# Software pipelining of the indexer, attention, spatial-mix and gate-transpose steps that run beside the main matmuls

A Trainium2 kernel in Tile, reviewed for correctness before it was run.

## The reference

~~~python
import math
import jax, jax.numpy as jnp
from jax import lax
import numpy as np
D_MODEL = 4096
BATCH = 1
SEQ = 256
DEPTH = 1
MIX_WIDTH = D_MODEL
W_A = MIX_WIDTH // 2
W_B = MIX_WIDTH - W_A
CHUNK = 128
A_HEADS = 16
A_HEAD_DIM = W_A // A_HEADS
HEAD_DIM = 128
B_HEADS = W_B // HEAD_DIM
B_KV_HEADS = 4
B_GROUP = B_HEADS // B_KV_HEADS
IDX_HEADS = 32
IDX_DIM = 128
TOPK_MAX = 256
Q_BLOCK = 128
NUM_BUCKETS = 32
MAX_DISTANCE = 128
EPS = 1e-6
NEG = -1e30
IN_SPLITS = (W_A, W_A, W_A,
             W_B, B_KV_HEADS * HEAD_DIM, B_KV_HEADS * HEAD_DIM, W_B,
             IDX_HEADS * IDX_DIM, IDX_DIM, IDX_HEADS)
N_IN = sum(IN_SPLITS)
kernel_name = "hybrid_gmlp_dsa_adaln_layer"
def rms_norm(x, g):
    xf = x.astype(jnp.float32)
    y = xf * lax.rsqrt(jnp.mean(xf * xf, axis=-1, keepdims=True) + EPS)
    return (y * g.astype(jnp.float32)).astype(x.dtype)
def layer_norm(x, g, b):
    xf = x.astype(jnp.float32)
    mu = jnp.mean(xf, axis=-1, keepdims=True)
    var = jnp.mean(jnp.square(xf - mu), axis=-1, keepdims=True)
    y = (xf - mu) * lax.rsqrt(var + EPS)
    return (y * g.astype(jnp.float32) + b.astype(jnp.float32)).astype(x.dtype)
def t5_bucket(dist):
    max_exact = NUM_BUCKETS // 2
    n = jnp.maximum(dist, 0)
    nf = jnp.maximum(n, 1).astype(jnp.float32)
    large = max_exact + (jnp.log(nf / max_exact) / math.log(MAX_DISTANCE / max_exact)
                         * (NUM_BUCKETS - max_exact)).astype(jnp.int32)
    large = jnp.minimum(large, NUM_BUCKETS - 1)
    return jnp.where(n < max_exact, n, large)
def chunked_sgu(u, v, ln_v_g, ln_v_b, w_s, b_s):
    B, S, _ = u.shape
    u = jax.nn.gelu(u)
    v = layer_norm(jax.nn.gelu(v), ln_v_g, ln_v_b)
    n_chunks = S // CHUNK
    v = v.reshape(B, n_chunks, CHUNK, A_HEADS, A_HEAD_DIM)
    u = u.reshape(B, n_chunks, CHUNK, A_HEADS, A_HEAD_DIM)
    ws = w_s * jnp.tril(jnp.ones((CHUNK, CHUNK), w_s.dtype))[None]
    sp = jnp.einsum('hts,bnshc->bnthc', ws, v) + b_s.T[None, None, :, :, None]
    return (u * sp).reshape(B, S, W_A)
def sparse_attention(q, k, v, q_idx, k_idx, w_idx, rel_bias, k_sel):
    B, S = q.shape[:2]
    n_blocks = S // Q_BLOCK
    s_pos = jnp.arange(S)
    qg = q.reshape(B, S, B_KV_HEADS, B_GROUP, HEAD_DIM)
    gather = jax.vmap(lambda seq, ids: seq[ids])
    k_idx32 = k_idx.astype(jnp.float32)
    def block(i):
        t0 = i * Q_BLOCK
        qb = lax.dynamic_slice_in_dim(qg, t0, Q_BLOCK, axis=1)
        qib = lax.dynamic_slice_in_dim(q_idx, t0, Q_BLOCK, axis=1)
        wib = lax.dynamic_slice_in_dim(w_idx, t0, Q_BLOCK, axis=1)
        t_pos = t0 + jnp.arange(Q_BLOCK)
        dots = jnp.einsum('bqhd,bsd->bqhs', qib.astype(jnp.float32), k_idx32)
        score = jnp.einsum('bqh,bqhs->bqs', wib.astype(jnp.float32), jax.nn.relu(dots))
        causal = s_pos[None, :] <= t_pos[:, None]
        score = jnp.where(causal[None], score, -jnp.inf)
        _, sel = lax.top_k(score, k_sel)
        valid = sel <= t_pos[None, :, None]
        ks = gather(k, sel)
        vs = gather(v, sel)
        logits = jnp.einsum('bqgrd,bqkgd->bqgrk', qb, ks).astype(jnp.float32) * (HEAD_DIM ** -0.5)
        bias = rel_bias[t5_bucket(t_pos[None, :, None] - sel)].astype(jnp.float32)
        bias = bias.reshape(B, Q_BLOCK, k_sel, B_KV_HEADS, B_GROUP).transpose(0, 1, 3, 4, 2)
        logits = jnp.where(valid[:, :, None, None, :], logits + bias, NEG)
        p = jax.nn.softmax(logits, axis=-1).astype(vs.dtype)
        o = jnp.einsum('bqgrk,bqkgd->bqgrd', p, vs)
        return o.reshape(B, Q_BLOCK, W_B)
    out = lax.map(block, jnp.arange(n_blocks))
    return out.transpose(1, 0, 2, 3).reshape(B, S, W_B)
def hybrid_layer(x, c, w_ada, b_ada, norm_g, w_in, ln_v_g, ln_v_b, w_s, b_s,
                 q_norm_g, k_norm_g, out_norm_a_g, out_norm_b_g, w_out, rel_bias, k_sel):
    B, S, D = x.shape
    mod = jax.nn.silu(c) @ w_ada + b_ada
    shift, scale, gate = jnp.split(mod, 3, axis=-1)
    h = rms_norm(x, norm_g) * (1 + scale[:, None, :]) + shift[:, None, :]
    z = h @ w_in
    offs = np.cumsum(IN_SPLITS)[:-1].tolist()
    uA, vA, gA, qB, kB, vB, gB, qI, kI, wI = jnp.split(z, offs, axis=-1)
    yA = chunked_sgu(uA, vA, ln_v_g, ln_v_b, w_s, b_s)
    q = rms_norm(qB.reshape(B, S, B_HEADS, HEAD_DIM), q_norm_g)
    k = rms_norm(kB.reshape(B, S, B_KV_HEADS, HEAD_DIM), k_norm_g)
    v = vB.reshape(B, S, B_KV_HEADS, HEAD_DIM)
    q_idx = qI.reshape(B, S, IDX_HEADS, IDX_DIM)
    w_idx = wI * (IDX_HEADS ** -0.5 * IDX_DIM ** -0.5)
    yB = sparse_attention(q, k, v, q_idx, kI, w_idx, rel_bias, k_sel)
    yA = rms_norm(yA, out_norm_a_g) * jax.nn.silu(gA)
    yB = rms_norm(yB, out_norm_b_g) * jax.nn.silu(gB)
    y = jnp.concatenate([yA, yB], axis=-1) @ w_out
    return x + gate[:, None, :] * y
def setup_inputs(seed: int = 0) -> dict:
    key = jax.random.key(seed)
    ks = jax.random.split(key, 16)
    f = jnp.float32
    nrm = lambda k, shape: jax.random.normal(k, shape, f)
    return {
        "x": nrm(ks[0], (BATCH, SEQ, D_MODEL)),
        "c": nrm(ks[1], (BATCH, D_MODEL)),
        "w_ada": nrm(ks[2], (DEPTH, D_MODEL, 3 * D_MODEL)) * (0.5 * D_MODEL ** -0.5),
        "b_ada": nrm(ks[3], (DEPTH, 3 * D_MODEL)) * 0.01,
        "norm_g": 1.0 + 0.02 * nrm(ks[4], (DEPTH, D_MODEL)),
        "w_in": nrm(ks[5], (DEPTH, D_MODEL, N_IN)) * D_MODEL ** -0.5,
        "ln_v_g": 1.0 + 0.02 * nrm(ks[6], (DEPTH, W_A)),
        "ln_v_b": 0.02 * nrm(ks[7], (DEPTH, W_A)),
        "w_s": nrm(ks[8], (DEPTH, A_HEADS, CHUNK, CHUNK)) * (0.5 * CHUNK ** -0.5),
        "b_s": 1.0 + 0.1 * nrm(ks[9], (DEPTH, A_HEADS, CHUNK)),
        "q_norm_g": 1.0 + 0.02 * nrm(ks[10], (DEPTH, HEAD_DIM)),
        "k_norm_g": 1.0 + 0.02 * nrm(ks[11], (DEPTH, HEAD_DIM)),
        "rel_bias": 0.5 * nrm(ks[12], (NUM_BUCKETS, B_HEADS)),
        "out_norm_a_g": 1.0 + 0.02 * nrm(ks[13], (DEPTH, W_A)),
        "out_norm_b_g": 1.0 + 0.02 * nrm(ks[14], (DEPTH, W_B)),
        "w_out": nrm(ks[15], (DEPTH, MIX_WIDTH, D_MODEL)) * MIX_WIDTH ** -0.5,
    }
def reference(x, c, w_ada, b_ada, norm_g, w_in, ln_v_g, ln_v_b, w_s, b_s,
              q_norm_g, k_norm_g, rel_bias, out_norm_a_g, out_norm_b_g, w_out):
    k_sel = min(TOPK_MAX, x.shape[1] // 4)
    for l in range(DEPTH):
        x = hybrid_layer(x, c, w_ada[l], b_ada[l], norm_g[l], w_in[l], ln_v_g[l], ln_v_b[l],
                         w_s[l], b_s[l], q_norm_g[l], k_norm_g[l], out_norm_a_g[l],
                         out_norm_b_g[l], w_out[l], rel_bias, k_sel)
    return x
_first_inputs = setup_inputs
def setup_inputs(seed=0):
    import zlib
    import numpy as np
    out = dict(_first_inputs(seed))
    spreads = {}
    factors = {'b_ada': 4.719,
     'norm_g': 4.726,
     'ln_v_g': 8.0,
     'ln_v_b': 8.0,
     'b_s': 4.18,
     'q_norm_g': 8.0,
     'k_norm_g': 8.0,
     'out_norm_a_g': 8.0,
     'out_norm_b_g': 8.0}
    for name, (base, spread) in spreads.items():
        noise = np.random.default_rng([zlib.crc32(name.encode()), seed]).standard_normal(out[name].shape)
        drawn = base * np.exp(spread * noise) if base else spread * noise
        out[name] = __import__('jax').numpy.asarray(drawn.astype(out[name].dtype))
    for name, factor in factors.items():
        out[name] = (out[name] * factor).astype(out[name].dtype)
    return out
_narrow_inputs = setup_inputs
def setup_inputs(seed=0):
    out = dict(_narrow_inputs(seed))
    wider = {'ln_v_g': 8.08, 'ln_v_b': 8.59, 'out_norm_a_g': 4.43, 'out_norm_b_g': 4.47}
    for name, times in wider.items():
        mean = out[name].mean()
        out[name] = (mean + times * (out[name] - mean)).astype(out[name].dtype)
    return out
_drawn_inputs = setup_inputs
def setup_inputs(seed=0):
    import zlib
    import numpy as np
    out = dict(_drawn_inputs(seed))
    spreads = {}
    factors = {}
    for name, (base, spread) in spreads.items():
        noise = np.random.default_rng([zlib.crc32(name.encode()), seed]).standard_normal(out[name].shape)
        drawn = base * np.exp(spread * noise) if base else spread * noise
        out[name] = __import__('jax').numpy.asarray(drawn.astype(out[name].dtype))
    for name, factor in factors.items():
        out[name] = (out[name] * factor).astype(out[name].dtype)
    return out
~~~

## The kernel before

This version passed the check below.

~~~python
import math
from contextlib import ExitStack
import concourse.bass as bass
import concourse.tile as tile
from concourse import mybir
from concourse._compat import with_exitstack
from concourse.masks import make_identity
F32 = mybir.dt.float32
F32R = mybir.dt.float32r
AF = mybir.ActivationFunctionType
OP = mybir.AluOpType
AX = mybir.AxisListType
P = 128
NT = 2
D = 4096
KC = D // P
WA = 2048
WB = 2048
O_UA, O_VA, O_GA = 0, 2048, 4096
O_QB, O_KB, O_VB, O_GB = 6144, 8192, 8704, 9216
O_QI, O_KW = 11264, 15360
HEADS, KV, GROUP = 16, 4, 4
IDX_HEADS = 32
TOPK = 64
BUCKETS = 32
MAX_DIST = 128
NB = 384
EPS = 1e-6
FILL = -(2.0 ** 127)
MARK = -1.5 * (2.0 ** 127)
NEG = -1e30
BLOCKS = [2] * 16
WBUFS = 4
LEAD_1, LEAD = 4, 3
POOL_EARLY, POOL_REST = 400, 216
MIX_TILES = 10
ATTEND_TILES = 68
GATE_TILES, GATE_AFTER = 200, 35
@with_exitstack
def layer(ctx, tc, x, c, w_ada, b_ada, norm_g, w_in, ln_v_g, ln_v_b, w_s, b_s, q_norm_g,
          k_norm_g, rel_bias, out_norm_a_g, out_norm_b_g, w_out, onehot, out):
    nc = tc.nc
    PS = bass.MemoryType.PSUM
    cp = ctx.enter_context(tc.tile_pool(name="consts", bufs=1))
    zp = ctx.enter_context(tc.tile_pool(name="z", bufs=1))
    hp = ctx.enter_context(tc.tile_pool(name="h", bufs=1))
    wp = ctx.enter_context(tc.tile_pool(name="w", bufs=WBUFS))
    sp = ctx.enter_context(tc.tile_pool(name="split", bufs=2))
    t4 = ctx.enter_context(tc.tile_pool(name="t4", bufs=5))
    s2 = ctx.enter_context(tc.tile_pool(name="s2", bufs=3))
    tiny = ctx.enter_context(tc.tile_pool(name="tiny", bufs=1))
    mm = ctx.enter_context(tc.tile_pool(name="mm", bufs=4, space=PS))
    ap = ctx.enter_context(tc.tile_pool(name="acc", bufs=1, space=PS))
    ms = ctx.enter_context(tc.tile_pool(name="ms", bufs=2, space=PS))
    dp = ctx.enter_context(tc.tile_pool(name="scratch", bufs=1, space=bass.MemoryType.DRAM))
    def misc():
        return ms.tile([P, 512], F32, name="ms_ps", tag="ms")
    def small(shape, name):
        return tiny.tile(shape, F32, name=name)
    x_t = x[0].rearrange("(n p) d -> p n d", p=P)
    out_t = out[0].rearrange("(n p) d -> p n d", p=P)
    w_in_t = w_in[0].rearrange("(k p) n -> p k n", p=P)
    w_out_t = w_out[0].rearrange("(k p) n -> p k n", p=P)
    w_ada_t = w_ada[0].rearrange("(k p) (s n) -> p k s n", p=P, s=3)
    ssx = small([P, NT, 4], "ssx")
    xs, xT = [], {}
    starts = [sum(BLOCKS[:b]) for b in range(len(BLOCKS))]
    def load_x(i):
        q, n = divmod(i, NT)
        xt = zp.tile([P, 1024], F32, name="xs", tag=("q0", "q1", "v3", "v2", "q3", "q2", "vb", "k")[i])
        nc.sync.dma_start(xt, x_t[:, n, q * 1024:(q + 1) * 1024])
        xs.append(xt)
        junk = t4.tile([P, 1024], F32, name="xjunk", tag="t4")
        nc.scalar.activation(junk, xt, AF.Square, accum_out=ssx[:, n, q:q + 1])
    v1 = s2.tile([P, 512], F32, name="v1", tag="s2")
    v2 = s2.tile([P, 512], F32, name="v2", tag="s2")
    columns = [(v1[0:32, :P], c[0].rearrange("(r k) -> r k", k=P)),
               (v1[32:96, :P], b_ada[0, 0:2 * D].rearrange("(r k) -> r k", k=P)),
               (v1[96:128, :P], norm_g[0].rearrange("(r k) -> r k", k=P)),
               (v2[0:16, :P], out_norm_a_g[0].rearrange("(r k) -> r k", k=P)),
               (v2[16:32, :P], out_norm_b_g[0].rearrange("(r k) -> r k", k=P)),
               (v2[32:48, :P], b_s[0]), (v2[48:49, :P], q_norm_g), (v2[49:50, :P], k_norm_g)]
    for i, (dst, src) in enumerate(columns):
        load_x(i)
        nc.sync.dma_start(dst, src)
    ident = cp.tile([P, P], F32, name="ident")
    make_identity(nc, ident)
    one = cp.tile([P, 1], F32, name="one")
    nc.vector.memset(one, 1.0)
    keep = cp.tile([P, P], F32, name="keep")
    nc.vector.memset(keep, 1.0)
    ones = cp.tile([P, P], F32R, name="ones")
    nc.scalar.activation(ones, keep, AF.Copy)
    nc.gpsimd.affine_select(keep, keep, pattern=[[1, P]], compare_op=OP.is_ge, fill=0.0,
                            base=0, channel_multiplier=-1)
    flip = cp.tile([P, P], F32, name="flip")
    nc.vector.memset(flip, 0.0)
    nc.gpsimd.affine_select(flip, flip, pattern=[[1, P]], compare_op=OP.not_equal, fill=1.0,
                            base=1 - P, channel_multiplier=1)
    mhalf = cp.tile([P, 1], F32, name="mhalf")
    nc.vector.memset(mhalf, -0.5)
    cols1 = cp.tile([P, P], F32, name="cols1")
    tp = misc()
    nc.tensor.transpose(tp[:, :P], v1[:, :P], ident)
    nc.vector.tensor_copy(cols1, tp[:, :P])
    cols2 = cp.tile([P, 50], F32, name="cols2")
    tp = misc()
    nc.tensor.transpose(tp[:, :50], v2[:50, :P], ident[:50, :50])
    nc.vector.tensor_copy(cols2, tp[:, :50])
    csil = cp.tile([P, KC], F32, name="csil")
    nc.scalar.activation(csil, cols1[:, 0:32], AF.Silu)
    b1 = cp.tile([P, KC], F32, name="b1")
    nc.vector.tensor_scalar(b1, cols1[:, 64:96], 1.0, None, op0=OP.add)
    gqk = cp.tile([P, 1], F32, name="gqk")
    nc.vector.tensor_mul(gqk, cols2[:, 48:49], cols2[:, 49:50])
    def rsqrt_mean(dst, ss, n, width, post=None):
        nc.vector.tensor_scalar(dst, ss, 1.0 / width, EPS, op0=OP.mult, op1=OP.add)
        nc.gpsimd.tensor_tensor(dst, dst, mhalf.to_broadcast([P, n]), op=OP.pow)
        if post is not None:
            nc.vector.tensor_scalar(dst, dst, post, None, op0=OP.mult)
    def ada_gemv(s0, ns, d0, width, tag="t4", first=False):
        acc = ap.tile([P, 2, 512], F32, name="acc")
        per = 1024 // (ns * width)
        two = 2 * width <= 512
        w = 2 * width if two else width if ns == 2 else 512
        for k0 in range(0, KC, per):
            spare = first and k0 // per % 2
            wt = wp.tile([P, per, ns, width], F32, name="wa", tag="raw" if spare else "wa",
                         bufs=WBUFS if spare else 2)
            for kk in range(per):
                nc.sync.dma_start(wt[:, kk], w_ada_t[:, k0 + kk, s0:s0 + ns, d0:d0 + width])
            for kk in range(per):
                k = k0 + kk
                if two:
                    parts = [(wt[:, kk].rearrange("p s w -> p (s w)"), acc[:, k % 2, :w])]
                elif ns == 2:
                    parts = [(wt[:, kk, s], acc[:, s, :w]) for s in range(2)]
                else:
                    parts = [(wt[:, kk, 0, s * 512:(s + 1) * 512], acc[:, s]) for s in range(2)]
                if first:
                    if k == 0:
                        nc.vector.memset(acc[:, 0], 0.0)
                    g = 32 * (k % 4)
                    nc.tensor.matmul(acc[g:g + 1, 0, :w], csil[:, k:k + 1], parts[0][0],
                                     start=k < 4, stop=k >= KC - 4)
                    continue
                for src, dst in parts:
                    if k < (2 if two else 1):
                        nc.vector.tensor_scalar(dst, src, csil[:, k:k + 1], None, op0=OP.mult)
                    else:
                        nc.vector.scalar_tensor_tensor(dst, src, csil[:, k:k + 1], dst,
                                                       op0=OP.mult, op1=OP.add)
            yield
        accs = (t4 if tag == "t4" else zp).tile([P, 2, 512], F32, name="accs", tag=tag)
        if first:
            accs = accs.rearrange("p a b -> p (a b)")[:, :w]
            nc.scalar.activation(accs, acc[:, 0, :w], AF.Copy)
            return accs.rearrange("p (s w) -> p s w", s=2)
        nc.scalar.activation(accs[:, 1 if two else slice(0, 2), :w], acc[:, 1 if two else slice(0, 2), :w], AF.Copy)
        if two:
            accs = accs.rearrange("p a b -> p (a b)")
            nc.vector.tensor_add(accs[:, :w], acc[:, 0, :w], accs[:, 512:512 + w])
            accs = accs[:, :w].rearrange("p (s w) -> p s w", s=2)
        return accs
    def turn_x(b):
        nk = BLOCKS[b]
        xT[b] = hp.tile([P, nk, 256], F32, name=f"xT{starts[b]}", tag=f"hl{starts[b]}")
        for j in range(0, nk, 2):
            nj = min(2, nk - j)
            tp = mm.tile([P, 512], F32, name="x_ps", tag="mm")
            for jj in range(nj):
                q, k = divmod(starts[b] + j + jj, 8)
                for n in range(NT):
                    nc.tensor.transpose(tp[:, jj * 256 + n * P:jj * 256 + (n + 1) * P],
                                        xs[2 * q + n][:, k * P:(k + 1) * P], ident)
            dst = xT[b][:, j:j + nj].rearrange("p a b -> p (a b)")
            if b % 2:
                nc.vector.tensor_copy(dst, tp[:, :nj * 256])
            else:
                nc.scalar.activation(dst, tp[:, :nj * 256], AF.Copy)
    def finish_x():
        rx = small([P, NT], "rx")
        nc.vector.tensor_reduce(rx, ssx, AX.X, OP.add)
        rsqrt_mean(rx, rx, NT, float(D))
        for i in range(8):
            r = rx[:, i % NT:i % NT + 1]
            if i % 2 == 0:
                nc.vector.tensor_scalar(xs[i], xs[i], r, None, op0=OP.mult)
            else:
                nc.scalar.mul(xs[i], xs[i], r)
        turn_x(0)
    h_hi, h_lo = {}, {}
    first_tile = []
    def make_h(b):
        k0, nk = starts[b], BLOCKS[b]
        w = nk * P
        accs = yield from ada_gemv(0, 2, k0 * P, w, first=b == 0)
        mp = misc()
        for s in range(2):
            for j in range(nk):
                nc.tensor.matmul(mp[:, s * nk + j:s * nk + j + 1], accs[:, s, j * P:(j + 1) * P],
                                 one, start=True, stop=True)
        md = tiny.tile([P, 2, 4], F32, name="md", tag="md", bufs=2)
        nc.vector.tensor_add(md[:, 0, :nk], mp[:, 0:nk], cols1[:, 32 + k0:32 + k0 + nk])
        nc.vector.tensor_add(md[:, 1, :nk], mp[:, nk:2 * nk], b1[:, k0:k0 + nk])
        nc.vector.tensor_mul(md[:, 1, :nk], md[:, 1, :nk], cols1[:, 96 + k0:96 + k0 + nk])
        hh = hp.tile([P, nk, 256], F32R, name=f"hh{k0}")
        ht = s2.tile([P, nk, 256], F32, name="ht", tag="s2")
        for j in range(nk):
            nc.scalar.activation(hh[:, j], xT[b][:, j], AF.Identity, scale=md[:, 1, j:j + 1],
                                 bias=md[:, 0, j:j + 1])
        if b == 0:
            first_tile.append(split(w_in_t, 0, nk, early[0][0], early[0][1]))
        for j in range(nk):
            nc.scalar.activation(ht[:, j], xT[b][:, j], AF.Identity, scale=md[:, 1, j:j + 1],
                                 bias=md[:, 0, j:j + 1])
        hl = hp.tile([P, nk, 256], F32R, name=f"hl{k0}", tag=f"hl{k0}")
        nc.gpsimd.tensor_sub(hl, ht, hh.bitcast(F32))
        yield
        for j in range(nk):
            h_hi[k0 + j] = hh[:, j]
            h_lo[k0 + j] = hl[:, j]
    beside = []
    pool_cols = [POOL_EARLY]
    def later(steps, gen, tiles, after=0):
        beside.append([gen, steps / tiles, -after * steps / tiles])
        return beside[-1]
    def tick():
        for b in list(beside):
            b[2] += b[1]
            while b[2] >= 1.0:
                b[2] -= 1.0
                if next(b[0], "end") == "end":
                    beside.remove(b)
                    break
    def finish(*which):
        for b in which or list(beside):
            for _ in b[0]:
                pass
            if b in beside:
                beside.remove(b)
    def split(src, k0, nk, c0, w):
        raw = wp.tile([P, 2, 512], F32, name="raw")
        raw = raw[:, :nk]
        dma = nc.sync.dma_start(raw[:, :, :w], src[:, k0:k0 + nk, c0:c0 + w])
        hi = sp.tile([P, 2, 512], F32R, name="whi")
        lo = sp.tile([P, 2, 512], F32R, name="wlo")
        hi, lo = hi[:, :nk], lo[:, :nk]
        nc.scalar.activation(hi[:, :, :w], raw[:, :, :w], AF.Copy)
        cut = w - (pool_cols[0] * w // 512) // 2 * 2
        hif = hi.bitcast(F32)
        nc.vector.tensor_sub(lo[:, :, :cut], raw[:, :, :cut], hif[:, :, :cut])
        nc.gpsimd.tensor_sub(lo[:, :, cut:w], raw[:, :, cut:w], hif[:, :, cut:w])
        with tc.issue_after(dma.ins):
            tick()
        return hi, lo
    def product(src, ah, al, order, c0, w, end=False):
        ps = [mm.tile([P, 512], F32, name="mm_ps", tag="mm") for _ in range(NT)]
        n_k = len(order)
        for i in range(0, n_k, 2):
            nk = min(2, n_k - i)
            hi, lo = first_tile.pop() if first_tile else split(src, order[i], nk, c0, w)
            todo = [(part, kk, n) for part in range(3) for kk in range(nk) for n in range(NT)]
            if end and i + nk == n_k:
                todo.sort(key=lambda t: t[2])
            for part, kk, n in todo:
                k = order[i + kk]
                a = al if part == 1 else ah
                b = lo if part == 2 else hi
                nc.tensor.matmul(ps[n][:, :w], a[k][:, n * P:(n + 1) * P], b[:, kk, :w],
                                 start=(i + kk == 0 and part == 0),
                                 stop=(i + kk == n_k - 1 and part == 2))
        return ps
    groups = {}
    early = []
    def add_group(name, c0, w):
        groups[name] = zp.tile([P, NT, w], F32, name=name, tag=name)
        early.append((c0, w, [(name, 0, w)]))
    for g in range(7):
        add_group(f"qi{g}", O_QI + 512 * g, 512)
    groups["qi7"] = zp.tile([P, NT, 512], F32, name="qi7", tag="qi7")
    groups["kw"] = zp.tile([P, NT, 160], F32, name="kw", tag="kw")
    early.append((O_KW - 512, 336, [("qi7", 0, 336)]))
    early.append((O_KW - 176, 336, [("qi7", 336, 176), ("kw", 0, 160)]))
    n_idx = len(early)
    for g in range(4):
        add_group(f"v{g}", O_VA + 512 * g, 512)
    for g in range(4):
        add_group(f"q{g}", O_QB + 512 * g, 512)
    add_group("k", O_KB, 512)
    add_group("vb", O_VB, 512)
    for g in range(4):
        groups[f"u{g}"] = t4.tile([P, NT, 512], F32, name=f"u{g}", tag="t4")
        early.append((O_UA + 512 * g, 512, [(f"u{g}", 0, 512)]))
    rb_d = dp.tile([HEADS, NB], F32, name="rb_d")
    yb = {}
    ix = {}
    norms = {}
    def indexer():
        t = t4.tile([P, 1024], F32, name="ix", tag="t4")
        kiT, mask = t[:, :256], t[:, 640:]
        score = [t[:, 256:384], t[:, 384:640]]
        ix.update(mask=mask, score=score)
        rbt = cp.tile([BUCKETS, HEADS], F32, name="rbt")
        nc.sync.dma_start(rbt, rel_bias)
        oh = s2.tile([BUCKETS, 512], F32, name="oh", tag="s2")
        nc.sync.dma_start(oh[:, :NB], onehot)
        tp = misc()
        nc.tensor.matmul(tp[:HEADS, :NB], rbt, oh[:, :NB], start=True, stop=True)
        rbs = s2.tile([HEADS, 512], F32, name="rbs", tag="s2")
        nc.vector.tensor_copy(rbs[:, :NB], tp[:HEADS, :NB])
        nc.sync.dma_start(rb_d, rbs[:, :NB])
        yield
        kw = groups["kw"]
        tp = misc()
        for n in range(NT):
            nc.tensor.transpose(tp[:, n * P:(n + 1) * P], kw[:, n, :P], ident)
        nc.vector.tensor_copy(kiT, tp[:, :256])
        tp = misc()
        for n in range(NT):
            nc.tensor.matmul(tp[:, n * IDX_HEADS:(n + 1) * IDX_HEADS], flip, kw[:, n, P:160],
                             start=True, stop=True)
        wi = small([P, NT, IDX_HEADS], "wi")
        nc.vector.tensor_scalar(wi.rearrange("p a b -> p (a b)"), tp[:, :NT * IDX_HEADS],
                                IDX_HEADS ** -0.5 * P ** -0.5, None, op0=OP.mult)
        yield
        for g in range(8):
            for n in range(NT):
                S = P * (n + 1)
                per = 512 // S
                tp = misc()
                for hh in range(4):
                    nc.tensor.transpose(tp[:, hh * P:(hh + 1) * P], groups[f"qi{g}"][:, n, hh * P:(hh + 1) * P],
                                        flip)
                qt = s2.tile([P, 512], F32, name="qit", tag="s2")
                nc.scalar.activation(qt, tp, AF.Copy)
                for h0 in range(0, 4, per):
                    dots = misc()
                    for a in range(per):
                        nc.tensor.matmul(dots[:, a * S:(a + 1) * S], qt[:, (h0 + a) * P:(h0 + a + 1) * P],
                                         kiT[:, :S], start=True, stop=True)
                    r = s2.tile([P, 512], F32, name="rel", tag="s2")
                    nc.scalar.activation(r, dots, AF.Relu)
                    for a in range(per):
                        hd = g * 4 + h0 + a
                        ws = wi[:, n, hd:hd + 1]
                        if hd == 0:
                            nc.vector.tensor_scalar(score[n], r[:, :S], ws, None, op0=OP.mult)
                        else:
                            nc.vector.scalar_tensor_tensor(score[n], r[:, a * S:(a + 1) * S], ws, score[n],
                                                           op0=OP.mult, op1=OP.add)
                yield
    ssa = small([P, NT, 4], "ssa")
    ssb = small([P, NT, 4], "ssb")
    def sum_squares(dst, z, g):
        for n in range(NT):
            j = s2.tile([P, 512], F32, name="junk", tag="s2")
            nc.scalar.activation(j, z[:, n], AF.Square, accum_out=dst[:, n, g:g + 1])
    def rms(ss, name):
        r = small([P, NT], name)
        nc.vector.tensor_reduce(r, ss, AX.X, OP.add)
        rsqrt_mean(r, r, NT, float(WA))
        return r
    def attend():
        mask, score = ix["mask"], ix["score"]
        for n in range(NT):
            S = P * (n + 1)
            sc = score[n]
            m = mask[:, :P] if n == 0 else mask[:, P:]
            nc.gpsimd.affine_select(sc, sc, pattern=[[-1, S]], compare_op=OP.is_ge, fill=FILL,
                                    base=n * P + P - 1, channel_multiplier=-1)
            mx = small([P, 8], f"mx{n}")
            for _ in range(TOPK // 8):
                nc.vector.max(mx, sc)
                nc.vector.match_replace(out=sc, in_to_replace=mx, in_values=sc, imm_value=MARK)
            nc.vector.tensor_scalar(m, sc, MARK, None, op0=OP.is_equal)
            nc.vector.tensor_scalar(m, m, 1.0, -NEG, op0=OP.subtract, op1=OP.mult)
            nc.gpsimd.affine_select(m, m, pattern=[[-1, S]], compare_op=OP.is_ge, fill=NEG,
                                    base=n * P + P - 1, channel_multiplier=-1)
            yield
        ssq = small([P, NT, HEADS], "ssq")
        ssk = small([P, NT, KV], "ssk")
        for n in range(NT):
            for h in range(KV):
                j = s2.tile([P, P], F32, name="junk", tag="s2")
                nc.scalar.activation(j, groups["k"][:, n, h * P:(h + 1) * P], AF.Square,
                                     accum_out=ssk[:, n, h:h + 1])
            for h in range(HEADS):
                j = s2.tile([P, P], F32, name="junk", tag="s2")
                nc.scalar.activation(j, groups[f"q{h // 4}"][:, n, (h % 4) * P:(h % 4 + 1) * P], AF.Square,
                                     accum_out=ssq[:, n, h:h + 1])
                if h % 4 == 3:
                    yield
        rk = small([P, NT * KV], "rk")
        rsqrt_mean(rk, ssk.rearrange("p a b -> p (a b)"), NT * KV, float(P))
        rq = small([P, NT * HEADS], "rq")
        rsqrt_mean(rq, ssq.rearrange("p a b -> p (a b)"), NT * HEADS, float(P))
        yield
        tp = misc()
        nc.tensor.matmul(tp[:, :NT * HEADS], flip, rq, start=True, stop=True)
        nc.vector.tensor_scalar(rq, tp[:, :NT * HEADS], P ** -0.5, None, op0=OP.mult)
        kT = zp.tile([P, KV, 256], F32, name="kT", tag="qi0")
        for n in range(NT):
            for h in range(KV):
                kk = groups["k"][:, n, h * P:(h + 1) * P]
                nc.vector.tensor_scalar(kk, kk, rk[:, n * KV + h:n * KV + h + 1], None, op0=OP.mult)
        yield
        for h in range(0, KV, 2):
            tp = misc()
            for a in range(2):
                for n in range(NT):
                    nc.tensor.transpose(tp[:, a * 256 + n * P:a * 256 + (n + 1) * P],
                                        groups["k"][:, n, (h + a) * P:(h + a + 1) * P], ident)
            nc.vector.tensor_scalar(kT[:, h:h + 2].rearrange("p a b -> p (a b)"), tp, gqk[:, 0:1], None,
                                    op0=OP.mult)
        yield
        for g in range(4):
            zq = groups[f"q{g}"]
            qT = []
            for n in range(NT):
                tp = misc()
                for hh in range(4):
                    nc.tensor.transpose(tp[:, hh * P:(hh + 1) * P], zq[:, n, hh * P:(hh + 1) * P], flip)
                qt = s2.tile([P, 512], F32, name="qt", tag="s2")
                nc.scalar.activation(qt, tp, AF.Copy)
                qT.append(qt)
            for hh in range(4):
                h = 4 * g + hh
                wk = zp.tile([P, 1024], F32, name="wk", tag=f"qi{1 + h % 3}")
                T, TM, L = wk[:, 0:256], wk[:, 256:640], wk[:, 640:1024]
                row = rb_d[h:h + 1, :]
                nc.sync.dma_start(T, bass.AP(tensor=row.tensor, offset=row.offset, ap=[[1, P], [1, 256]]))
                nc.gpsimd.tensor_add(TM[:, :P], T[:, P:], mask[:, :P])
                nc.gpsimd.tensor_add(TM[:, P:], T, mask[:, P:])
                lg = misc()
                st = tiny.tile([P, 3 * NT], F32, name="st", tag="st", bufs=3)
                for n in range(NT):
                    a, S = n * P, P * (n + 1)
                    nc.tensor.matmul(lg[:, a:a + S], qT[n][:, hh * P:(hh + 1) * P], kT[:, g, :S],
                                     start=True, stop=True)
                for n in range(NT):
                    a, S = n * P, P * (n + 1)
                    nc.vector.scalar_tensor_tensor(L[:, a:a + S], lg[:, a:a + S],
                                                   rq[:, n * HEADS + h:n * HEADS + h + 1], TM[:, a:a + S],
                                                   op0=OP.mult, op1=OP.add)
                for n in range(NT):
                    a, S = n * P, P * (n + 1)
                    nc.vector.tensor_reduce(st[:, n:n + 1], L[:, a:a + S], AX.X, OP.max, negate=True)
                for n in range(NT):
                    a, S = n * P, P * (n + 1)
                    nc.scalar.activation(L[:, a:a + S], L[:, a:a + S], AF.Exp, bias=st[:, n:n + 1],
                                         accum_out=st[:, 2 + n:3 + n])
                nc.vector.reciprocal(st[:, 4:6], st[:, 2:4])
                for n in range(NT):
                    a, S = n * P, P * (n + 1)
                    nc.vector.tensor_scalar(L[:, a:a + S], L[:, a:a + S], st[:, 4 + n:5 + n], None, op0=OP.mult)
                tp = misc()
                for i in range(3):
                    nc.tensor.transpose(tp[:, i * P:(i + 1) * P], L[:, i * P:(i + 1) * P], flip)
                pT = s2.tile([P, 512], F32, name="pT", tag="s2")
                nc.scalar.activation(pT[:, :NB], tp[:, :NB], AF.Copy)
                vv = [groups["vb"][:, n, g * P:(g + 1) * P] for n in range(NT)]
                o = misc()
                nc.tensor.matmul(o[:, :P], pT[:, :P], vv[0], start=True, stop=True)
                nc.tensor.matmul(o[:, P:2 * P], pT[:, P:2 * P], vv[0], start=True, stop=False)
                nc.tensor.matmul(o[:, P:2 * P], pT[:, 2 * P:3 * P], vv[1], start=False, stop=True)
                nc.scalar.activation(zq[:, :, hh * P:(hh + 1) * P],
                                     o[:, :NT * P].rearrange("p (n d) -> p n d", n=NT), AF.Copy)
                yield
            yb[g] = zq
            sum_squares(ssb, zq, g)
            yield
        norms["b"] = rms(ssb, "rb")
    def norm_v():
        stats = small([P, NT, 4, 6], "stats")
        for g in range(4):
            z = groups[f"v{g}"]
            nc.scalar.activation(z, z, AF.Gelu_apprx_tanh)
            for n in range(NT):
                nc.vector.bn_stats(stats[:, n, g], z[:, n])
            yield
        mv = small([P, NT, 2], "mv")
        for n in range(NT):
            nc.vector.bn_aggr(mv[:, n], stats[:, n].rearrange("p a b -> p (a b)"))
        rv = small([P, NT], "rv")
        nc.vector.tensor_scalar(rv, mv[:, :, 1], EPS, None, op0=OP.add)
        nc.gpsimd.tensor_tensor(rv, rv, mhalf.to_broadcast([P, NT]), op=OP.pow)
        for g in range(4):
            z = groups[f"v{g}"]
            lg = s2.tile([P, 512], F32, name="lng", tag="s2")
            lb = s2.tile([P, 512], F32, name="lnb", tag="s2")
            for t, src in ((lg, ln_v_g), (lb, ln_v_b)):
                r = src[0:1, g * 512:(g + 1) * 512]
                nc.sync.dma_start(t, bass.AP(tensor=r.tensor, offset=r.offset, ap=[[0, P], [1, 512]]))
            for n in range(NT):
                nc.vector.scalar_tensor_tensor(z[:, n], z[:, n], mv[:, n, 0:1], lg,
                                               op0=OP.subtract, op1=OP.mult)
            for n in range(NT):
                nc.vector.scalar_tensor_tensor(z[:, n], z[:, n], rv[:, n:n + 1], lb,
                                               op0=OP.mult, op1=OP.add)
            yield
    made = [0]
    def all_h():
        for b in range(len(BLOCKS)):
            yield from make_h(b)
            made[0] += 1
    per_chunk = [len(early) * -(-nk // 2) for nk in BLOCKS]
    need = [sum(-(-KC // (4 // nk)) + 1 for nk in BLOCKS[:b + 1]) for b in range(len(BLOCKS))]
    at = [sum(per_chunk[:b]) for b in range(len(BLOCKS))]
    hs = all_h()
    steps, owed = 0, 0.0
    def pace(tile):
        nonlocal steps, owed
        rate = max([(need[b] - steps) / max(at[b] - (LEAD_1 if b == 1 else LEAD) - tile, 1.0)
                    for b in range(len(BLOCKS)) if need[b] > steps] + [0.0])
        owed += rate
        while owed >= 1.0:
            owed -= 1.0
            steps += 1
            next(hs, None)
    tile_no = 0
    def paced():
        nonlocal tile_no
        while True:
            pace(tile_no)
            tile_no += 1
            yield
    finish_x()
    while made[0] < 1:
        next(hs)
        steps += 1
    for b in range(1, len(BLOCKS)):
        turn_x(b)
    pacer = later(1, paced(), 1)
    for b, nk in enumerate(BLOCKS):
        k0 = starts[b]
        while made[0] < b + 1:
            next(hs, None)
            steps += 1
        last = b + 1 == len(BLOCKS)
        if last:
            beside.remove(pacer)
        for e, (c0, w, parts) in enumerate(early):
            if last and e == n_idx:
                later(20, indexer(), (len(early) - e) * nk // 2)
            if last and e == n_idx + 4:
                later(9, norm_v(), (len(early) - e) * nk // 2)
            ps = product(w_in_t, h_hi, h_lo, list(range(k0, k0 + nk)), c0, w)
            for n in range(NT):
                a = 0
                for name, z0, zw in parts:
                    z, p = groups[name][:, n, z0:z0 + zw], ps[n][:, a:a + zw]
                    if k0 == 0:
                        nc.scalar.activation(z, p, AF.Copy)
                    else:
                        nc.vector.tensor_add(z, z, p)
                    a += zw
    finish()
    every = list(range(KC))
    def mix(g):
        z = groups[f"v{g}"]
        wr = s2.tile([P, 4, P], F32, name="wsr", tag="s2")
        nc.sync.dma_start(wr, w_s[0, 4 * g:4 * g + 4].rearrange("h t s -> t h s"))
        tp = misc()
        for hh in range(4):
            nc.tensor.transpose(tp[:, hh * P:(hh + 1) * P], wr[:, hh], ident)
        wT = s2.tile([P, 4, P], F32, name="wsT", tag="s2")
        nc.vector.tensor_mul(wT, tp.rearrange("p (h t) -> p h t", h=4),
                             keep[:, None, :].to_broadcast([P, 4, P]))
        u = groups[f"u{g}"]
        nc.scalar.activation(u, u, AF.Gelu_apprx_tanh)
        for h0 in range(0, 4, 2):
            m = misc()
            for a in range(2):
                hc = slice((h0 + a) * P, (h0 + a + 1) * P)
                mv_ = m[:, a * 256:(a + 1) * 256].rearrange("p (n c) -> p n c", n=NT)
                nc.tensor.matmul(mv_, wT[:, h0 + a], z[:, :, hc], start=True, stop=True)
                h = 4 * g + h0 + a
                nc.vector.scalar_tensor_tensor(z[:, :, hc], mv_, cols2[:, 32 + h:33 + h], u[:, :, hc],
                                               op0=OP.add, op1=OP.mult)
        sum_squares(ssa, z, g)
    def mixes():
        for g in range(4):
            mix(g)
            yield
        norms["a"] = rms(ssa, "ra")
        pool_cols[0] = POOL_REST
    att = later(34, attend(), ATTEND_TILES)
    mixed = later(4, mixes(), MIX_TILES)
    y_hi, y_lo = {}, {}
    def gate_branch(c0, ztag, ltag, before, gcol, kbase):
        for g in range(4):
            ps = product(w_in_t, h_hi, h_lo, every, c0 + 512 * g, 512)
            if g == 0:
                r = before()
            z = groups[f"{ztag}{g}"]
            sg = t4.tile([P, NT, 512], F32, name="sg", tag="t4")
            for n in range(NT):
                nc.scalar.activation(sg[:, n], ps[n], AF.Silu)
                nc.vector.scalar_tensor_tensor(z[:, n], z[:, n], r[:, n:n + 1], sg[:, n],
                                               op0=OP.mult, op1=OP.mult)
            tps = []
            for j0 in range(0, 4, 2):
                tp = misc()
                for a in range(2):
                    for n in range(NT):
                        nc.tensor.transpose(tp[:, a * 256 + n * P:a * 256 + (n + 1) * P],
                                            z[:, n, (j0 + a) * P:(j0 + a + 1) * P], ident)
                tps.append(tp)
            yh = zp.tile([P, 4, 256], F32R, name=f"yh{kbase}_{g}", tag=f"{ztag}{g}")
            yl = zp.tile([P, 4, 256], F32R, name=f"yl{kbase}_{g}", tag=ltag(g))
            for j in range(4):
                src = tps[j // 2][:, (j % 2) * 256:(j % 2 + 1) * 256]
                gc = cols2[:, gcol + 4 * g + j:gcol + 4 * g + j + 1]
                nc.scalar.mul(yh[:, j], src, gc)
                nc.vector.scalar_tensor_tensor(yl[:, j], src, gc, yh[:, j].bitcast(F32),
                                               op0=OP.mult, op1=OP.subtract)
                y_hi[kbase + 4 * g + j] = yh[:, j]
                y_lo[kbase + 4 * g + j] = yl[:, j]
    gates = {}
    def make_gate(i):
        accs = yield from ada_gemv(2, 1, 1024 * i, 1024, ("t4", "k", "vb", "k")[i])
        br = wp.tile([1, 1024], F32, name="br", tag="wa", bufs=2)
        nc.sync.dma_start(br, b_ada[0:1, 2 * D + 1024 * i:2 * D + 1024 * (i + 1)])
        fl = accs.rearrange("p a b -> p (a b)")
        nc.vector.tensor_add(fl[0:1], fl[0:1], br)
        for a in range(2):
            hi = s2.tile([P, 512], F32R, name="ghi", tag="s2")
            lo = s2.tile([P, 512], F32R, name="glo", tag="s2")
            nc.scalar.activation(hi, accs[:, a], AF.Copy)
            nc.gpsimd.tensor_sub(lo, accs[:, a], hi.bitcast(F32))
            yield
            m = misc()
            nc.tensor.matmul(m, ones, hi, start=True, stop=False)
            nc.tensor.matmul(m, ones, lo, start=False, stop=True)
            nc.scalar.activation(accs[:, a], m, AF.Copy)
            gates[2 * i + a] = accs[:, a]
        yield
    def all_gates():
        for i in range(4):
            yield from make_gate(i)
    def branch_a():
        finish(mixed)
        return norms["a"]
    def branch_b():
        finish(att)
        return norms["b"]
    gat = later(4 * 35, all_gates(), GATE_TILES, GATE_AFTER)
    gate_branch(O_GA, "v", lambda g: f"qi{4 + g}", branch_a, 0, 0)
    gate_branch(O_GB, "q", lambda g: f"qi{g}", branch_b, 16, 16)
    for g in range(8):
        ps = product(w_out_t, y_hi, y_lo, every, 512 * g, 512, end=g == 7)
        xt = t4.tile([P, NT, 512], F32, name="xres", tag="t4")
        nc.sync.dma_start(xt, x_t[:, :, 512 * g:512 * (g + 1)])
        while g not in gates:
            next(gat[0])
        for n in range(NT):
            t = s2.tile([P, 512], F32, name="yt", tag="s2")
            nc.vector.tensor_mul(t, ps[n], gates[g])
            (nc.vector if g == 7 and n else nc.gpsimd).tensor_add(t, t, xt[:, n])
            nc.sync.dma_start(out_t[:, n, 512 * g:512 * (g + 1)], t)
_INS = ['x', 'c', 'w_ada', 'b_ada', 'norm_g', 'w_in', 'ln_v_g', 'ln_v_b', 'w_s', 'b_s', 'q_norm_g',
        'k_norm_g', 'rel_bias', 'out_norm_a_g', 'out_norm_b_g', 'w_out']
_OUTS = [((1, 256, 4096), 'float32')]
def _bucket_onehot():
    import numpy as np
    n = np.maximum(255 - np.arange(NB), 0)
    half = BUCKETS // 2
    nf = np.maximum(n, 1).astype(np.float32)
    big = half + (np.log(nf / np.float32(half)) / np.float32(math.log(MAX_DIST / half))
                  * np.float32(BUCKETS - half)).astype(np.int32)
    bucket = np.where(n < half, n, np.minimum(big, BUCKETS - 1))
    return (np.arange(BUCKETS)[:, None] == bucket[None, :]).astype(np.float32)
def kernel(**inputs):
    import numpy as _np
    import concourse.bacc as _bacc
    import concourse.tile as _tile
    from concourse import mybir as _mybir
    from concourse.bass_utils import run_bass_kernel_spmd as _run
    nc = _bacc.Bacc("TRN2", target_bir_lowering=False, num_devices=1)
    arrays, args = {}, []
    for name in _INS + ['onehot']:
        a = _bucket_onehot() if name == 'onehot' else _np.ascontiguousarray(inputs[name])
        arrays[f"in_{name}_dram"] = a
        args.append(nc.dram_tensor(f"in_{name}_dram", a.shape, _mybir.dt.from_np(a.dtype),
                                   kind="ExternalInput").ap())
    for i, (shape, dtype) in enumerate(_OUTS):
        dt = _mybir.dt.from_np(_np.dtype(dtype))
        args.append(nc.dram_tensor(f"out_{i}_dram", shape, dt, kind="ExternalOutput").ap())
    with _tile.TileContext(nc) as tc:
        layer(tc, *args)
    r = _run(nc, [arrays], core_ids=[0])
    got = tuple(r.results[0][f"out_{i}_dram"] for i in range(len(_OUTS)))
    return got[0]
~~~

## The change

The change keeps TensorE from waiting on the helper work interleaved with the streamed matmuls. The indexer transposes the next query tile one step early. Attention becomes a three-stage pipeline over heads (`weigh`, `turn_p`, `apply`), with the transposed probabilities stored in the head's own `wk` tile. The spatial mix is cut in two by a `yield`, and the transpose and hi/lo split of each gated group is queued as `turn_y`, to run one weight tile into the next product.

~~~diff
--- before.py
+++ after.py
@@ -323,34 +323,40 @@
         wi = small([P, NT, IDX_HEADS], "wi")
         nc.vector.tensor_scalar(wi.rearrange("p a b -> p (a b)"), tp[:, :NT * IDX_HEADS],
                                 IDX_HEADS ** -0.5 * P ** -0.5, None, op0=OP.mult)
         yield
-        for g in range(8):
-            for n in range(NT):
-                S = P * (n + 1)
-                per = 512 // S
-                tp = misc()
-                for hh in range(4):
-                    nc.tensor.transpose(tp[:, hh * P:(hh + 1) * P], groups[f"qi{g}"][:, n, hh * P:(hh + 1) * P],
-                                        flip)
-                qt = s2.tile([P, 512], F32, name="qit", tag="s2")
-                nc.scalar.activation(qt, tp, AF.Copy)
-                for h0 in range(0, 4, per):
-                    dots = misc()
-                    for a in range(per):
-                        nc.tensor.matmul(dots[:, a * S:(a + 1) * S], qt[:, (h0 + a) * P:(h0 + a + 1) * P],
-                                         kiT[:, :S], start=True, stop=True)
-                    r = s2.tile([P, 512], F32, name="rel", tag="s2")
-                    nc.scalar.activation(r, dots, AF.Relu)
-                    for a in range(per):
-                        hd = g * 4 + h0 + a
-                        ws = wi[:, n, hd:hd + 1]
-                        if hd == 0:
-                            nc.vector.tensor_scalar(score[n], r[:, :S], ws, None, op0=OP.mult)
-                        else:
-                            nc.vector.scalar_tensor_tensor(score[n], r[:, a * S:(a + 1) * S], ws, score[n],
-                                                           op0=OP.mult, op1=OP.add)
-                yield
+        def turned(g, n):
+            tp = misc()
+            for hh in range(4):
+                nc.tensor.transpose(tp[:, hh * P:(hh + 1) * P], groups[f"qi{g}"][:, n, hh * P:(hh + 1) * P],
+                                    flip)
+            qt = s2.tile([P, 512], F32, name="qit", tag="s2")
+            nc.scalar.activation(qt, tp, AF.Copy)
+            return qt
+        turn = [(g, n) for g in range(8) for n in range(NT)]
+        ahead = turned(*turn[0])
+        for i, (g, n) in enumerate(turn):
+            qt = ahead
+            S = P * (n + 1)
+            per = 512 // S
+            for h0 in range(0, 4, per):
+                dots = misc()
+                for a in range(per):
+                    nc.tensor.matmul(dots[:, a * S:(a + 1) * S], qt[:, (h0 + a) * P:(h0 + a + 1) * P],
+                                     kiT[:, :S], start=True, stop=True)
+                r = s2.tile([P, 512], F32, name="rel", tag="s2")
+                nc.scalar.activation(r, dots, AF.Relu)
+                for a in range(per):
+                    hd = g * 4 + h0 + a
+                    ws = wi[:, n, hd:hd + 1]
+                    if hd == 0:
+                        nc.vector.tensor_scalar(score[n], r[:, :S], ws, None, op0=OP.mult)
+                    else:
+                        nc.vector.scalar_tensor_tensor(score[n], r[:, a * S:(a + 1) * S], ws, score[n],
+                                                       op0=OP.mult, op1=OP.add)
+            if i + 1 < len(turn):
+                ahead = turned(*turn[i + 1])
+            yield
     ssa = small([P, NT, 4], "ssa")
     ssb = small([P, NT, 4], "ssb")
     def sum_squares(dst, z, g):
         for n in range(NT):
@@ -413,63 +419,74 @@
                                         groups["k"][:, n, (h + a) * P:(h + a + 1) * P], ident)
             nc.vector.tensor_scalar(kT[:, h:h + 2].rearrange("p a b -> p (a b)"), tp, gqk[:, 0:1], None,
                                     op0=OP.mult)
         yield
-        for g in range(4):
-            zq = groups[f"q{g}"]
-            qT = []
+        def turn_q(g):
+            out = []
             for n in range(NT):
                 tp = misc()
                 for hh in range(4):
-                    nc.tensor.transpose(tp[:, hh * P:(hh + 1) * P], zq[:, n, hh * P:(hh + 1) * P], flip)
+                    nc.tensor.transpose(tp[:, hh * P:(hh + 1) * P], groups[f"q{g}"][:, n, hh * P:(hh + 1) * P],
+                                        flip)
                 qt = s2.tile([P, 512], F32, name="qt", tag="s2")
                 nc.scalar.activation(qt, tp, AF.Copy)
-                qT.append(qt)
-            for hh in range(4):
-                h = 4 * g + hh
-                wk = zp.tile([P, 1024], F32, name="wk", tag=f"qi{1 + h % 3}")
-                T, TM, L = wk[:, 0:256], wk[:, 256:640], wk[:, 640:1024]
-                row = rb_d[h:h + 1, :]
-                nc.sync.dma_start(T, bass.AP(tensor=row.tensor, offset=row.offset, ap=[[1, P], [1, 256]]))
-                nc.gpsimd.tensor_add(TM[:, :P], T[:, P:], mask[:, :P])
-                nc.gpsimd.tensor_add(TM[:, P:], T, mask[:, P:])
-                lg = misc()
-                st = tiny.tile([P, 3 * NT], F32, name="st", tag="st", bufs=3)
-                for n in range(NT):
-                    a, S = n * P, P * (n + 1)
-                    nc.tensor.matmul(lg[:, a:a + S], qT[n][:, hh * P:(hh + 1) * P], kT[:, g, :S],
-                                     start=True, stop=True)
-                for n in range(NT):
-                    a, S = n * P, P * (n + 1)
-                    nc.vector.scalar_tensor_tensor(L[:, a:a + S], lg[:, a:a + S],
-                                                   rq[:, n * HEADS + h:n * HEADS + h + 1], TM[:, a:a + S],
-                                                   op0=OP.mult, op1=OP.add)
-                for n in range(NT):
-                    a, S = n * P, P * (n + 1)
-                    nc.vector.tensor_reduce(st[:, n:n + 1], L[:, a:a + S], AX.X, OP.max, negate=True)
-                for n in range(NT):
-                    a, S = n * P, P * (n + 1)
-                    nc.scalar.activation(L[:, a:a + S], L[:, a:a + S], AF.Exp, bias=st[:, n:n + 1],
-                                         accum_out=st[:, 2 + n:3 + n])
-                nc.vector.reciprocal(st[:, 4:6], st[:, 2:4])
-                for n in range(NT):
-                    a, S = n * P, P * (n + 1)
-                    nc.vector.tensor_scalar(L[:, a:a + S], L[:, a:a + S], st[:, 4 + n:5 + n], None, op0=OP.mult)
-                tp = misc()
-                for i in range(3):
-                    nc.tensor.transpose(tp[:, i * P:(i + 1) * P], L[:, i * P:(i + 1) * P], flip)
-                pT = s2.tile([P, 512], F32, name="pT", tag="s2")
-                nc.scalar.activation(pT[:, :NB], tp[:, :NB], AF.Copy)
-                vv = [groups["vb"][:, n, g * P:(g + 1) * P] for n in range(NT)]
-                o = misc()
-                nc.tensor.matmul(o[:, :P], pT[:, :P], vv[0], start=True, stop=True)
-                nc.tensor.matmul(o[:, P:2 * P], pT[:, P:2 * P], vv[0], start=True, stop=False)
-                nc.tensor.matmul(o[:, P:2 * P], pT[:, 2 * P:3 * P], vv[1], start=False, stop=True)
-                nc.scalar.activation(zq[:, :, hh * P:(hh + 1) * P],
-                                     o[:, :NT * P].rearrange("p (n d) -> p n d", n=NT), AF.Copy)
-                yield
-            yb[g] = zq
-            sum_squares(ssb, zq, g)
+                out.append(qt)
+            return out
+        def weigh(h, qT):
+            g, hh = divmod(h, 4)
+            wk = zp.tile([P, 1024], F32, name="wk", tag=f"qi{1 + h % 3}")
+            T, TM, L = wk[:, 0:256], wk[:, 256:640], wk[:, 640:1024]
+            row = rb_d[h:h + 1, :]
+            nc.sync.dma_start(T, bass.AP(tensor=row.tensor, offset=row.offset, ap=[[1, P], [1, 256]]))
+            nc.gpsimd.tensor_add(TM[:, :P], T[:, P:], mask[:, :P])
+            nc.gpsimd.tensor_add(TM[:, P:], T, mask[:, P:])
+            lg = misc()
+            st = tiny.tile([P, 3 * NT], F32, name="st", tag="st", bufs=3)
+            spans = [slice(n * P, n * P + P * (n + 1)) for n in range(NT)]
+            for n, a in enumerate(spans):
+                nc.tensor.matmul(lg[:, a], qT[n][:, hh * P:(hh + 1) * P], kT[:, g, :P * (n + 1)],
+                                 start=True, stop=True)
+            for n, a in enumerate(spans):
+                nc.vector.scalar_tensor_tensor(L[:, a], lg[:, a], rq[:, n * HEADS + h:n * HEADS + h + 1],
+                                               TM[:, a], op0=OP.mult, op1=OP.add)
+            for n, a in enumerate(spans):
+                nc.vector.tensor_reduce(st[:, n:n + 1], L[:, a], AX.X, OP.max, negate=True)
+            for n, a in enumerate(spans):
+                nc.scalar.activation(L[:, a], L[:, a], AF.Exp, bias=st[:, n:n + 1],
+                                     accum_out=st[:, 2 + n:3 + n])
+            nc.vector.reciprocal(st[:, 4:6], st[:, 2:4])
+            for n, a in enumerate(spans):
+                nc.vector.tensor_scalar(L[:, a], L[:, a], st[:, 4 + n:5 + n], None, op0=OP.mult)
+            return wk
+        def turn_p(wk):
+            tp = misc()
+            for i in range(3):
+                nc.tensor.transpose(tp[:, i * P:(i + 1) * P], wk[:, 640 + i * P:640 + (i + 1) * P], flip)
+            nc.scalar.activation(wk[:, 256:640], tp[:, :NB], AF.Copy)
+        def apply(h, wk):
+            g, hh = divmod(h, 4)
+            pT = wk[:, 256:640]
+            vv = [groups["vb"][:, n, g * P:(g + 1) * P] for n in range(NT)]
+            o = misc()
+            nc.tensor.matmul(o[:, :P], pT[:, :P], vv[0], start=True, stop=True)
+            nc.tensor.matmul(o[:, P:2 * P], pT[:, P:2 * P], vv[0], start=True, stop=False)
+            nc.tensor.matmul(o[:, P:2 * P], pT[:, 2 * P:3 * P], vv[1], start=False, stop=True)
+            nc.scalar.activation(groups[f"q{g}"][:, :, hh * P:(hh + 1) * P],
+                                 o[:, :NT * P].rearrange("p (n d) -> p n d", n=NT), AF.Copy)
+            if hh == 3:
+                yb[g] = groups[f"q{g}"]
+                sum_squares(ssb, yb[g], g)
+        qT, room = turn_q(0), {}
+        yield
+        for h in range(HEADS + 2):
+            if h >= 2:
+                apply(h - 2, room.pop(h - 2))
+            if 1 <= h <= HEADS:
+                turn_p(room[h - 1])
+            if h < HEADS:
+                room[h] = weigh(h, qT)
+                if h % 4 == 3 and h + 1 < HEADS:
+                    qT = turn_q(h // 4 + 1)
             yield
         norms["b"] = rms(ssb, "rb")
     def norm_v():
         stats = small([P, NT, 4, 6], "stats")
@@ -568,8 +585,9 @@
         nc.vector.tensor_mul(wT, tp.rearrange("p (h t) -> p h t", h=4),
                              keep[:, None, :].to_broadcast([P, 4, P]))
         u = groups[f"u{g}"]
         nc.scalar.activation(u, u, AF.Gelu_apprx_tanh)
+        yield
         for h0 in range(0, 4, 2):
             m = misc()
             for a in range(2):
                 hc = slice((h0 + a) * P, (h0 + a + 1) * P)
@@ -580,14 +598,14 @@
                                                op0=OP.add, op1=OP.mult)
         sum_squares(ssa, z, g)
     def mixes():
         for g in range(4):
-            mix(g)
+            yield from mix(g)
             yield
         norms["a"] = rms(ssa, "ra")
         pool_cols[0] = POOL_REST
-    att = later(34, attend(), ATTEND_TILES)
-    mixed = later(4, mixes(), MIX_TILES)
+    att = later(32, attend(), ATTEND_TILES)
+    mixed = later(8, mixes(), MIX_TILES)
     y_hi, y_lo = {}, {}
     def gate_branch(c0, ztag, ltag, before, gcol, kbase):
         for g in range(4):
             ps = product(w_in_t, h_hi, h_lo, every, c0 + 512 * g, 512)
@@ -598,26 +616,29 @@
             for n in range(NT):
                 nc.scalar.activation(sg[:, n], ps[n], AF.Silu)
                 nc.vector.scalar_tensor_tensor(z[:, n], z[:, n], r[:, n:n + 1], sg[:, n],
                                                op0=OP.mult, op1=OP.mult)
-            tps = []
-            for j0 in range(0, 4, 2):
-                tp = misc()
-                for a in range(2):
-                    for n in range(NT):
-                        nc.tensor.transpose(tp[:, a * 256 + n * P:a * 256 + (n + 1) * P],
-                                            z[:, n, (j0 + a) * P:(j0 + a + 1) * P], ident)
-                tps.append(tp)
-            yh = zp.tile([P, 4, 256], F32R, name=f"yh{kbase}_{g}", tag=f"{ztag}{g}")
-            yl = zp.tile([P, 4, 256], F32R, name=f"yl{kbase}_{g}", tag=ltag(g))
-            for j in range(4):
-                src = tps[j // 2][:, (j % 2) * 256:(j % 2 + 1) * 256]
-                gc = cols2[:, gcol + 4 * g + j:gcol + 4 * g + j + 1]
-                nc.scalar.mul(yh[:, j], src, gc)
-                nc.vector.scalar_tensor_tensor(yl[:, j], src, gc, yh[:, j].bitcast(F32),
-                                               op0=OP.mult, op1=OP.subtract)
-                y_hi[kbase + 4 * g + j] = yh[:, j]
-                y_lo[kbase + 4 * g + j] = yl[:, j]
+            later(1, turn_y(z, g, ztag, ltag, gcol, kbase), 1, 1)
+    def turn_y(z, g, ztag, ltag, gcol, kbase):
+        tps = []
+        for j0 in range(0, 4, 2):
+            tp = misc()
+            for a in range(2):
+                for n in range(NT):
+                    nc.tensor.transpose(tp[:, a * 256 + n * P:a * 256 + (n + 1) * P],
+                                        z[:, n, (j0 + a) * P:(j0 + a + 1) * P], ident)
+            tps.append(tp)
+        yh = zp.tile([P, 4, 256], F32R, name=f"yh{kbase}_{g}", tag=f"{ztag}{g}")
+        yl = zp.tile([P, 4, 256], F32R, name=f"yl{kbase}_{g}", tag=ltag(g))
+        for j in range(4):
+            src = tps[j // 2][:, (j % 2) * 256:(j % 2 + 1) * 256]
+            gc = cols2[:, gcol + 4 * g + j:gcol + 4 * g + j + 1]
+            nc.scalar.mul(yh[:, j], src, gc)
+            nc.vector.scalar_tensor_tensor(yl[:, j], src, gc, yh[:, j].bitcast(F32),
+                                           op0=OP.mult, op1=OP.subtract)
+            y_hi[kbase + 4 * g + j] = yh[:, j]
+            y_lo[kbase + 4 * g + j] = yl[:, j]
+        yield
     gates = {}
     def make_gate(i):
         accs = yield from ada_gemv(2, 1, 1024 * i, 1024, ("t4", "k", "vb", "k")[i])
         br = wp.tile([1, 1024], F32, name="br", tag="wa", bufs=2)
~~~

## The check

The check is the build for the chip, then a run in the instruction-level simulator with its race detector on. The run must end, and the outputs must be finite and agree with the reference within bounds. The ways it can end:

A. it passes
B. a data race: two accesses to the same memory (SBUF, PSUM or DRAM) that nothing orders, a PSUM bank conflict among them
C. a semaphore race: a wait that different increments can meet, or an increment or clear that is not ordered with a wait and can change what the wait sees
D. deadlock or hang: instructions wait on each other for ever, whether the build finds the cycle, the simulator stops, or the run times out
E. NaN or inf turns up in an output or on the way
F. wrong values: finite, but they differ from the reference by more than the check allows
G. a read of memory that was never written or still holds another tile's data, or an access out of bounds
H. the build refuses the kernel: no space, an operand or instruction that the hardware rules do not allow, or a check of the builder such as low-precision accumulation
I. the chip stops the program with an error

## The review, before the run

Tile derives the semaphores, so the main risks are slot counts per tag, values used before Python has set them, and index slips. Tiles of one tag are first written in code order. If the number live in code order never exceeds `bufs`, the earliest unscheduled instruction can always proceed.

**`wk` rotation (tags `qi1`..`qi3`, one slot each).** `weigh(h)` allocates `qi{1+h%3}`, and the last reader is `apply(h)` in iteration h+2. The tag returns in iteration h+3. In iteration h+2 heads h, h+1 and h+2 occupy three different tags. For h=16, `turn_p(room[15])` and `apply(14)` run; for h=17, only `apply(15)` runs. Every `room` key exists when read.

**pT inside `wk[:, 256:640]`.** This is the old TM range. TM's last reader is the `scalar_tensor_tensor` in `weigh`, and `turn_p` overwrites it one iteration later. It is the same tile, so the WAR is tracked. The width is 384 = NB. L is still 640:1024, which `turn_p` reads with the right offsets.

**`s2` (3 slots) in attention.** `qT` holds two tiles. In iteration 5, `apply(3)` adds one junk tile at a time, making three. `turn_q(1)` follows `weigh(3, qT)`, the last use of the old pair. pT no longer needs a slot.

**`s2` against the other helpers.**
- `wT` now lives across the new yield in `mix`. Mixes step at 0.8 per tile, so they end by about tile 12, or in `finish(mixed)` after tile 16.
- Attention makes 32 steps over 68 tiles and reaches `turn_q(0)` at step 14, near tile 30. Beside `wT` stands at most one junk tile.
- `ghi`/`glo` first appear at gate step 33, tile (33+24.5)/0.7 ≈ 83. `branch_b` has finished attention by tile 80.
- In the indexer, the early `qit` plus `lng` and `lb` of `norm_v` is exactly three. The next `rel` comes after both are dead.

**PSUM `ms` (2 slots).** No `misc()` tile survives a yield. `turn_y` holds two with no other allocation between. Accumulation in `o` has the same start/stop flags as before, inside one uninterrupted step.

**`turn_y` delay.** `later(1, ..., 1, 1)` starts at -1.0. The first tick gives 0, the second gives 1.0 and runs the body, and the third removes it. The last group (k=28..31) is therefore filled at the second tile of the first output product, and `y_hi[28]` is first read at i=28. `z` is passed as an argument, so there is no late-binding slip.

**Tag reuse in `turn_y`.** `yh` takes z's own tag after z's transposes. `yl` of branch A takes `qi4`..`qi7`, free since the indexer finished. `yl` of branch B takes `qi0`..`qi3`, last used by `kT` and `wk`, and `finish(att)` has run by then.

**Overwriting q.** `apply` writes columns of `groups["q{g}"]`. `turn_q(g)` and the `ssq` sums have already read them. `ssb` gets all four groups through `hh == 3`, before `rms(ssb, "rb")`.

**Indexer.** `turn` lists the same 16 pairs in the same order. The first head still initialises `score[n]` for both n. The last trip skips the lookahead.

**Step counts.** Attention yields 2+8+3+1+18 = 32 times and mixes yield 8 times, matching `later(32, ...)` and `later(8, ...)`. `finish` covers any remainder.

**Other tags.** `t4`: the four `u` tiles die before `sg`, because `before()` runs first. `k`/`vb` reuse by the gates keeps its old tile numbers.

**Hardware rules and numerics.** The arithmetic is the same per head and per group. The new PSUM readers are ScalarE and VectorE, which the Trainium skill's "PSUM — Partial Sum Buffer" page allows; GpSimd reads none of it.

The place that deserves the least trust is `s2` at exactly three live tiles, in `apply` with `hh == 3` and in the indexer beside `norm_v`. Both fit by the counts above.

Chances: A 91%, B 1%, C 0.5%, D 3.5%, E 0.5%, F 1.5%, G 1%, H 0.7%, I 0.3%.

Forecast: A.

## The result

The version passed the check. It also gave the right result on a Trainium2 chip.

## Which parts matter

Each of these was run through the same check:

- the change without its part at lines 327 to 352 (from `for g in range(8):`) of the kernel before: passed the check

## Why

The version passed, and a run with the old indexer loop put back passed too. The attention, mix and gate parts therefore hold with or without the indexer lookahead. Those three parts were not run apart from each other, so what follows rests on the code.

**`wk` slots.** Each of the tags `qi1`, `qi2` and `qi3` has one slot, chosen by `tag=f"qi{1 + h % 3}"`. In loop trip h, `apply(h - 2, ...)` and `turn_p(room[h - 1])` come before `weigh(h, qT)`. Head h-3, the last user of that tag, was applied in trip h-1. The slot's readers thus all stand earlier in the code than its next writer. With a lag of four, `weigh(h)` would wait for a slot whose holder, head h-3, still has a reader later in the code. The kernel would then build only if the scheduler could move that later reader ahead (not run).

**Transposed probabilities.** `nc.scalar.activation(wk[:, 256:640], tp[:, :NB], AF.Copy)` overwrites the old TM span. TM's last readers are the `scalar_tensor_tensor` calls of `weigh`, one trip earlier, and both accesses go through one tile, so Tile orders them. The span is 384 wide, equal to `NB`, and stops where L begins at 640. A start of 320 would have run into L (not run).

**Three `s2` slots.**
- At `apply(3)`, in trip h=5, the `qT` pair of group 1 is live and `sum_squares` adds one junk tile at a time: three.
- `turn_q(1)` comes after `weigh(3, qT)`, the last reader of the old pair.
- In the indexer, one `qit` now lives across the `yield`. A `norm_v` step adds `lng` and `lb`, and uses both up before its own `yield`: three. `ht` of `make_h` cannot join them, because all of `h` is made before the last block's groups start.
- `wT` lives across the new `yield` of `mix`, while the attention steps of that time add one junk tile at a time. Mixes are finished at the latest by `branch_a`, after 16 tiles; `turn_q(0)` belongs to step 14 at 32/68 per tile, near tile 30.

A fourth tile live in code order would have left its writer waiting on a tile that still has a reader later in the code (not run).

**`ms` banks.** Every helper step uses up its `misc()` tiles before it yields. `turn_y` holds two at once, the full count, and opens no third. A `yield` between its transposes and its `yh` writes would have let other helpers ask for a third slot while two were held (not run).

**The late `turn_y`.** `later(1, ..., 1, 1)` starts its counter at -1.0. The first tick brings 0.0 and the second brings 1.0, so the body runs in the next product's second tile. The last group's `y_hi[28]` is wanted in the first output product at i=28, the fifteenth tile. The tick sits inside `split`, ahead of that tile's matmuls. With `after` at 15 the body would run at the sixteenth tick, and `a[k]` would meet a missing key while building (not run).

**Tags that `turn_y` takes.** `yh` takes z's tag after z's last transposes. In branch B, `yl` takes `qi0` to `qi3`, which held `kT` and `wk`; `finish(att)` has ended attention before the first B group is queued.

**Values.** Each head and group gets the same operations on the same operands. The `turn` list keeps the (g, n) order, so `score[n]` is still set at `hd == 0` and summed in the same order.

The evidence does not settle how much slack each place has, nor whether any overlap was gained; no timing is shown.

## On a chip

The check's race detector counts PSUM bank conflicts that nothing orders and reported none, but a simulator pass is not a run at the chip's own timing. The Trainium skill's "PSUM — Partial Sum Buffer" page says that two engines meeting in one bank and quadrant raise an error, and that colliding reads mostly get wrong data while colliding writes are mostly dropped. For this version the reported right result on a Trainium2 chip agrees with the simulator, as far as that run goes.

## The review in hindsight

The forecast was right. The deciding step was counting live tiles per tag in code order, above all `wk` over three tags and "`s2` at exactly three live tiles". The run with the old indexer loop takes away one of the two places trusted least, the lookahead beside `norm_v`, and the check passes with it and without it.

Two counts could have been tighter or fuller, neither to any harm. "In iteration h+2 heads h, h+1 and h+2 occupy three different tags" is true of the trip as a whole, but the load is smaller: `apply(h)` comes before `weigh(h+2)` in that trip, so only two heads must be live when the new one is written. The third tag gives room to overlap and, by code order, is not needed to avoid a deadlock (not run).

The `t4` line names the four `u` tiles but leaves out the `ix` tile, which holds the mask until attention ends. That makes five, the full `bufs=5`, until the mixes use up the `u` tiles one by one, at the latest in `branch_a`, ahead of the first `sg`. The conclusion stands, but the count was not written down.

## What to carry to other kernels

When steps are moved into a software pipeline, list for each tag the tiles live across every `yield`, and check that each slot's last reader stands before its next writer in the code. Do this for all helpers that can be active at once, using their step rates and the `finish` calls that bound them. For work queued to run later, count the ticks to its first run and compare with the first trip that reads its result. Here the counts came out exactly full in several places, and the version passed.
